# A change to a kernel

A Trainium2 kernel in raw Bass. Each change is traced through the code before it is run; then its result is given, and at the end why.

## The inputs

From the reference program:

~~~python
D_MODEL = 1024
BATCH = 1
SEQ = 512
DEPTH = 1
HG_HEADS = 8
HG_DK = 128
HG_DV = 128
HG_CHUNK = 64
RET_HEADS = 4
RET_DK = 256
RET_DV = 512
RET_CHUNK = 128
ROPE_BASE = 10000.0
PEER_HEADS = 8
PEER_NKEYS = 128
PEER_N_EXPERTS = PEER_NKEYS * PEER_NKEYS
PEER_QDIM = 256
PEER_HALF = PEER_QDIM // 2
PEER_TOPK = 16
PEER_BLOCK = 128
NORM_EPS = 1e-6
IN_SIZES = (HG_HEADS * HG_DK, HG_HEADS * HG_DK, HG_HEADS * HG_DV, HG_HEADS * HG_DV,
            RET_HEADS * RET_DK, RET_HEADS * RET_DK, RET_HEADS * RET_DV, RET_HEADS * RET_DV,
            D_MODEL, D_MODEL)
IN_WIDTH = (2 * HG_HEADS * HG_DK + 2 * HG_HEADS * HG_DV + 2 * RET_HEADS * RET_DK
            + 2 * RET_HEADS * RET_DV + 2 * D_MODEL)
CHUNK = 64
Q_BLOCK = 128
MIX = D_MODEL
W_LRU = MIX // 2
LRU_BLOCKS = 8
LRU_BW = W_LRU // LRU_BLOCKS
LRU_C = 8.0
CONV_A = 4
SB_HEADS = 4
SB_DH = MIX // 4 // SB_HEADS
SB_W = SB_HEADS * SB_DH
DF_HEADS = 4
DF_DV = MIX // 4 // DF_HEADS
DF_DQK = DF_DV // 2
CONV_FF = 3
def setup_inputs(seed=0):
    out = dict(first_inputs(seed))
    for name, value in second_inputs(seed + 1).items():
        if name != "x":
            out[name + "_2"] = value
    return out
def setup_inputs(seed=0):
    import zlib
    import numpy as np
    out = dict(_drawn_inputs(seed))
    spreads = {}
    factors = {'hg_norm_w': 3.133,
     'norm1_g_2': 3.236,
     'conv_a_b_2': 8.264,
     'b_rgate_2': 35.489,
     'b_igate_2': 33.208,
     'lam_k1_2': 8.0,
     'subln_g_2': 28.252,
     'norm2_g_2': 11.278,
     'conv_ff_b_2': 23.251,
     'final_g_2': 22.973}
    for name, (base, spread) in spreads.items():
        noise = np.random.default_rng([zlib.crc32(name.encode()), seed]).standard_normal(out[name].shape)
        drawn = base * np.exp(spread * noise) if base else spread * noise
        out[name] = __import__('jax').numpy.asarray(drawn.astype(out[name].dtype))
    for name, factor in factors.items():
        out[name] = (out[name] * factor).astype(out[name].dtype)
    return out
~~~

## The kernel

This version passes the check below. Parts that the changes do not touch are left out, as marked.

~~~python
import numpy as np
import concourse.bass as bass
from concourse import mybir
F32 = mybir.dt.float32
F32R = mybir.dt.float32r
U32 = mybir.dt.uint32
ACT = mybir.ActivationFunctionType
ALU = mybir.AluOpType
AX = mybir.AxisListType
P = 128
D = 1024
T = 512
KT = D // P
TT = T // P
EPS = 1e-6
HG_HEADS, HG_DK = 8, 128
RET_HEADS, RET_DK, RET_DV = 4, 256, 512
# ... lines 18 to 27 stand in the diff
FF = 2816
FF_TILES = FF // P
LAM_INIT = 0.8 - 0.6 * float(np.exp(-0.3 * 0))
LEVELS = [0, 64, 32, 16, 8, 4, 2, 1]
VEC = {}
_at = 0
for _name, _n in (("norm_mix", 8), ("bounds", 16), ("hg_norm", 8), ("norm_ffn", 8), ("final", 8),
# ... lines 35 to 40 left out
TAB = {}
# ... lines 42 to 51 left out
RAW = 4
class Count:
# ... lines 54 to 58 left out
    def due(self, sem, n=1, back=0):
        self.base[sem.name] = self.base.get(sem.name, 0) + n
        value = least = self.base[sem.name] - back
        for reg, deltas, first in self.loops:
            step = deltas.get(sem.name, 0)
            if step:
                value = value + reg * step
                least += step * first
        assert least >= 0 or isinstance(value, int), sem.name
        return max(value, 0) if isinstance(value, int) else value
    def once(self, body, *args):
        before = dict(self.base)
# ... lines 71 to 81 left out
    def repeat(self, n, body):
        self.once(body, 0)
        if n > 1:
            self.loop(1, n, body)
def build(nc, x, weights, vectors, tables, keys, lru_gates, out):
    top = nc.sbuf_base + (-nc.sbuf_base) % 64
    limit = nc.sbuf_usable_end
    def place(name, shape, at, dtype=F32):
        size = int(np.prod(shape[1:])) * 4
        assert top + at + size <= limit, (name, top + at + size, limit)
        return nc.alloc_sbuf_tensor_at(name, shape, dtype, offset=top + at)
    KB = 1024
    w_raw = place("w_raw", [P, RAW, 1024], 0)
    w_hi = place("w_hi", [P, 2, 1024], 16 * KB, F32R)
    w_lo = place("w_lo", [P, 2, 1024], 24 * KB, F32R)
    h_hi = place("h_hi", [P, KT, T], 32 * KB, F32R)
    h_lo = place("h_lo", [P, KT, T], 48 * KB, F32R)
    X0 = 64 * KB
    resid = place("resid", [P, KT, T], X0)
    SMALL = 80 * KB
# ... lines 102 to 107 stand in the diff
    vec = place("vec", [P, N_VEC], SMALL + 10 * KB + 832)
    TAB0 = SMALL + 10 * KB + 832 + 4 * N_VEC + (-4 * N_VEC) % 64
    tab = place("tab", [P, TAB["cos"][0]], TAB0)
    A0 = TAB0 + 4 * TAB["cos"][0]
    A0 += -A0 % 32
    def v(name, i=0, n=1):
        return vec[:, VEC[name][0] + i:VEC[name][0] + i + n]
# ... lines 115 to 143 left out
    ga = place("gate_a", [P, 8, T], A0 + 16 * KB)
    gb = place("gate_b", [P, 8, T], A0 + 32 * KB)
    or_hi = place("o_ret_hi", [P, 16, T], W0, F32R)
    or_lo = [place("o_ret_lo0", [P, 8, T], X0, F32R), place("o_ret_lo1", [P, 8, T], A0, F32R)]
# ... lines 148 to 154 stand in the diff
    S1 = A0 + 96 * KB
    top_s = place("top_s", [P, 16, TOPK], S1)
    top_u = place("top_u", [P, 16, TOPK], S1 + KB, U32)
    top_f = place("top_f", [P, 16, TOPK], S1 + 2 * KB)
    best_s = place("best_s", [P, PEER_HEADS, TOPK], S1 + 3 * KB)
    best_u = place("best_u", [P, CHOICES], S1 + 3 * KB + 512, U32)
    row_u = place("row_u", [P, 2, CHOICES], S1 + KB, U32)
    row_f = place("row_f", [P, 2, CHOICES], S1 + 4 * KB)
# ... lines 163 to 169 stand in the diff
    in2 = place("in2", [P, 16, T], A0)
    val2 = place("val2", [P, TT, 512], A0 + 32 * KB)
    mix_hi = place("mix_hi", [P, 8, T], A0 + 40 * KB, F32R)
    mix_lo = place("mix_lo", [P, 8, T], A0 + 56 * KB, F32R)
    B0 = A0 + 72 * KB
# ... lines 175 to 190 left out
    final = place("final", [P, KT, T], A0)
    bank = [nc.alloc_psum_tensor(f"bank{n}", [P, T], F32) for n in range(8)]
    gates = nc.dram_tensor("gates", (T // STAGED_TOKENS, NKEYS, NKEYS, STAGED_TOKENS), F32, kind="Internal").ap()
    def sem(name):
        return nc.alloc_semaphore(name)
# ... lines 196 to 201 left out
    distance_in, gates_out, out_done = (sem(n) for n in (
        "distance_in", "gates_out", "out_done"))
    hi_split, split_done, hot_gated = (sem(n) for n in (
        "hi_split", "split_done", "hot_gated"))
    tile_done, pair_used, sq_used, lev_done, far_done, o_done = (sem(n) for n in (
        "tile_done", "pair_used", "sq_used", "lev_done", "far_done", "o_done"))
    ret_s_done, ret_o_done, score_done, turned, batch_done, lru_gate_done = (sem(n) for n in (
# ... lines 209 to 211 left out
    acc_read_act, acc_read_dve, tok_read = (sem(n) for n in (
        "acc_read_act", "acc_read_dve", "tok_read"))
    act_step, sq_done, root_done, bounds_exp, logf_done, head_ready = (sem(n) for n in (
        "act_step", "sq_done", "root_done", "bounds_exp", "logf_done", "head_ready"))
    far_q_exp, lev_exp, att_far, o_read, rvh_ready, ret_o_read = (sem(n) for n in (
        "far_q_exp", "lev_exp", "att_far", "o_read", "rvh_ready", "ret_o_read"))
    score_read, scores_copied, best_exp, gate_read, ew_hi_ready, lam_exp = (sem(n) for n in (
        "score_read", "scores_copied", "best_exp", "gate_read", "ew_hi_ready", "lam_exp"))
    lam_ready, lru_gate_read, lru_decays, lru_root, lru_gelu, sb_ln = (sem(n) for n in (
        "lam_ready", "lru_gate_read", "lru_decays", "lru_root", "lru_gelu", "sb_ln"))
    sb_exp, df_exp, df_pt_read, df_o_read = (sem(n) for n in (
        "sb_exp", "df_exp", "df_pt_read", "df_o_read"))
    dve_step, eps_set, ones_set, h_ready, bounds_shifted, f_done = (sem(n) for n in (
# ... lines 225 to 230 stand in the diff
        "hot_ready", "weighted", "ew_ready", "x_added", "resid_ready", "lam_abs"))
    softplus_done, conv_done, lru_var, mixed_ready, sb_z_read, sb_sp_ready = (sem(n) for n in (
        "softplus_done", "conv_done", "lru_var", "mixed_ready", "sb_z_read", "sb_sp_ready"))
    sb_tail_read, sb_w_ready, sb_o_read, df_s_read, df_max, df_p_ready = (sem(n) for n in (
        "sb_tail_read", "sb_w_ready", "sb_o_read", "df_s_read", "df_max", "df_p_ready"))
    ff_silu, ff_ready, down_read, final_done = (sem(n) for n in (
        "ff_silu", "ff_ready", "down_read", "final_done"))
    START, at = {}, 0
    for name, n in STREAM:
        START[name] = at
        at += n
    START["end"] = at
    ACT_READ, at = {}, 0
# ... lines 244 to 249 left out
    def f32(t):
        return t.bitcast(F32)
# ... lines 252 to 254 left out
    def _(sp):
# ... lines 256 to 264 left out
        def load_run(first, n):
            def four(i):
# ... lines 267 to 290 left out
        def group(g):
            first = START["experts"] + g * (2 * GROUP)
            def four(i):
# ... lines 294 to 297 left out
            def four_values(i):
                for s in range(RAW):
                    load(first + GROUP + i * RAW + s, s)
            c.repeat(GROUP // RAW, four_values)
        c.once(group, 1)
        c.loop(2, NKEYS // GROUP, group)
        rest = N_STREAM - START["in_2"]
# ... lines 305 to 313 stand in the diff
        one_col = ones[:, 0:1]
        pool.wait_ge(ones_set, c.due(ones_set))
        def split(slot):
            pair = slot % 2
            pool.wait_ge(raw_loaded[slot], c.due(raw_loaded[slot], 16))
            pool.wait_ge(tile_done, c.due(tile_done, 1, back=2))
            nc.gpsimd.tensor_tensor(w_hi[:, pair, :], w_raw[:, slot, :], one_col.to_broadcast((P, 1024)), ALU.mult).then_inc(hi_split, 1)
            pool.wait_ge(hi_split, c.due(hi_split))
            nc.gpsimd.tensor_tensor(w_lo[:, pair, :], w_raw[:, slot, :], f32(w_hi[:, pair, :]), ALU.subtract).then_inc(split_done, 1)
            pool.wait_ge(split_done, c.due(split_done))
        def four(i):
            for s in range(RAW):
# ... lines 326 to 344 stand in the diff
    @block.tensor
    def _(pe):
        c = Count(pe, pe_passed)
        mm = nc.tensor.matmul
        def settle():
            pe.wait_ge(acc_read_act, c.due(acc_read_act, 0))
            pe.wait_ge(acc_read_dve, c.due(acc_read_dve, 0))
            pe.wait_ge(tok_read, c.due(tok_read, 0))
        def three(out_, hi, lo, rhs_hi, rhs_lo, first, last):
            mm(out_, hi, rhs_hi, start=first, stop=False)
            mm(out_, hi, rhs_lo, start=False, stop=False)
            return mm(out_, lo, rhs_hi, start=False, stop=last)
        def tile_fm(p, rhs_hi, rhs_lo, acc, first=True, last=True):
            pe.wait_ge(split_done, c.due(split_done))
            for k in range(KT):
                col = slice(k * P, (k + 1) * P)
                ins = three(acc, w_hi[:, p, col], w_lo[:, p, col], rhs_hi[:, k, :], rhs_lo[:, k, :],
                            first and k == 0, last and k == KT - 1)
            ins.then_inc(tile_done, 1)
        def tiles_fm(n, rhs_hi, rhs_lo, read):
            def two(i):
                for p in range(2):
                    pe.wait_ge(read, c.due(read, 1, back=2))
                    tile_fm(p, rhs_hi, rhs_lo, bank[p][:])
            c.repeat(n // 2, two)
# ... lines 370 to 375 stand in the diff
                pe.wait_ge(split_done, c.due(split_done))
                for k2 in range(2):
                    k = 2 * j + k2
                    col = slice(k2 * 512, k2 * 512 + 512)
                    for tt in range(TT):
                        tok = slice(tt * P, tt * P + P)
                        o = bank[2 + tt][:]
                        mm(o, h_hi[:, k, tok], w_hi[:, j % 2, col], start=k == 0, stop=False)
                        mm(o, h_hi[:, k, tok], w_lo[:, j % 2, col], start=False, stop=False)
                        ins = mm(o, h_lo[:, k, tok], w_hi[:, j % 2, col], start=False, stop=k == KT - 1)
                ins.then_inc(tile_done, 1)
        def dense_tm(groups):
            settle()
# ... lines 389 to 400 stand in the diff
            if part == 0:
                pe.wait_ge(acc_read_act, c.due(acc_read_act, 1, back=2))
                pe.wait_ge(split_done, c.due(split_done))
            for k in (2 * part, 2 * part + 1):
                col = slice(k * P, (k + 1) * P)
                ins = three(acc, w_hi[:, p, col], w_lo[:, p, col], h_hi[:, k, :], h_lo[:, k, :], k == 0, k == KT - 1)
            if part == 3:
                ins.then_inc(tile_done, 1)
        def hgrn_head(i, p):
            def level(lhs, rhs, l):
                pe.wait_ge(lev_read, c.due(lev_read, 1, back=2))
                for j in range(TT):
                    tok = slice(j * P, j * P + P)
                    ins = mm(bank[2 + l % 2][:, tok], lhs[:, tok], rhs[:, tok], start=j == 0, stop=j == TT - 1)
# ... lines 415 to 430 left out
            for j in range(TT):
                ins = mm(bank[6][:, j * P:T], head_v[p][:, j, :], att[:, j * 640:j * 640 + T - j * P], start=j == 0, stop=j == TT - 1)
# ... lines 433 to 445 left out
        def ret_head(i):
            pe.wait_ge(rot_ready, c.due(rot_ready))
            for j in range(TT):
                pe.wait_ge(ret_att, c.due(ret_att, 1, back=2))
                for k in range(2):
                    ins = mm(bank[2 + j % 2][:, 0:T - j * P], rot_k[:, k, j * P:j * P + P], rot_q[:, k, j * P:T],
# ... lines 452 to 456 left out
            for m in range(4):
                pe.wait_ge(ret_o_read, c.due(ret_o_read, 1, back=2))
                for j in range(TT):
                    ins = mm(bank[4 + m % 2][:, j * P:T], rvh[:, j, m * P:m * P + P], ratt[:, j * 512:j * 512 + T - j * P],
                             start=j == 0, stop=j == TT - 1)
                ins.then_inc(ret_o_done, 1)
            for m in range(4):
# ... lines 464 to 466 left out
                mm(bank[6][:], ones[:], sq[:, m % 2, :], start=m == 0, stop=m == 3).then_inc(sq_used, 1)
# ... lines 468 to 472 left out
        dense_fm(16, h_hi, h_lo, acc_read_act)
        pe.wait_ge(gated, c.due(gated, 16))
        settle()
        def two_deep(i):
            for n in range(2):
                pe.wait_ge(acc_read_dve, c.due(acc_read_dve, 1, back=2))
# ... lines 479 to 489 stand in the diff
            pe.wait_ge(score_read, c.due(score_read, 4, back=4))
            for n in range(16):
                ins = mm(bank[2 + n // 4][:, n % 4 * P:n % 4 * P + P], peer_q[:, n, tt * P:tt * P + P], sub_keys[:, n, :],
                         start=n % 4 == 0, stop=n % 4 == 3)
            ins.then_inc(score_done, 1)
        pe.wait_ge(score_read, c.due(score_read, 0))
        def turn():
            pe.wait_ge(chosen_done, c.due(chosen_done))
            for n in range(3):
# ... lines 499 to 515 stand in the diff
            gate_lot()
        tiles_fm(GROUP - sum(FIRST_KEYS), h_hi, h_lo, acc_read_act)
        pe.wait_ge(gate_read, c.due(gate_read, 0))
        def expert_values():
            for half in range(2):
                banks = [bank[(2 + half * 4 + m) % 8] for m in range(4)]
                pe.wait_ge(x_added, c.due(x_added, 4, back=8))
                pe.wait_ge(acc_read_act, c.due(acc_read_act, 0))
                def values(i, first, last):
                    for p in range(2):
                        pe.wait_ge(split_done, c.due(split_done))
                        for e in range(2):
                            pe.wait_ge(ew_ready, c.due(ew_ready))
                            for m in range(4):
                                col = slice(e * 512 + m * P, e * 512 + m * P + P)
                                ins = three(banks[m][:], w_hi[:, p, col], w_lo[:, p, col], ew_hi[:, e, :], ew_lo[:, e, :],
                                            first and p == 0 and e == 0, last and p == 1 and e == 1)
                            ins.then_inc(pair_used if e == 0 else tile_done, 1)
# ... lines 534 to 538 left out
        def group(g):
            pe.wait_ge(x_added, c.due(x_added, 0))
            dense_fm(GROUP, h_hi, h_lo, acc_read_act)
            expert_values()
        c.once(group, 1)
        c.loop(2, NKEYS // GROUP, group)
# ... lines 545 to 552 stand in the diff
            pe.wait_ge(lru_gate_read, c.due(lru_gate_read, 2, back=2))
            mm(bank[6][:], lru_w[:, n, :], lru[n % 2][:], start=True, stop=True)
            mm(bank[7][:], lru_w[:, 4 + n, :], lru[n % 2][:], start=True, stop=True).then_inc(lru_gate_done, 1)
            tiles_fm(2, h_hi, h_lo, acc_read_act)
        dense_tm(1)
        settle()
# ... lines 559 to 568 left out
        def sb_tails(h):
            pe.wait_ge(sb_sp_ready, c.due(sb_sp_ready, TT))
            for j in range(TT):
                pe.wait_ge(sb_tail_read, c.due(sb_tail_read, 1, back=2))
                acc = bank[j % 2]
                for j2 in range(j, TT):
                    ins = mm(acc[:, (j2 - j) * P:T - j * P], t_("later") if j2 == j else ones[:], sbw[:, j2, 0:T - j2 * P],
                             start=j2 == j, stop=j2 == TT - 1)
                ins.then_inc(sb_tail_done, 1)
        def sb_out(h):
# ... lines 579 to 581 left out
            for j in range(TT):
                ins = mm(bank[6][head_row(h), j * P:T], val2[:, j, h * 64:h * 64 + 64], sbw[:, j, 0:T - j * P],
# ... lines 584 to 591 left out
        def df_turn(h, i):
            pe.wait_ge(df_p_ready, c.due(df_p_ready))
            pe.wait_ge(df_pt_read, c.due(df_pt_read, 1, back=1))
            for j in range(i + 1):
                ins = nc.tensor.transpose(bank[4][:, j * P:j * P + P], dfp[:, j * P:j * P + P], t_("identity"))
            ins.then_inc(df_pt_done, 1)
        def df_out(h):
# ... lines 599 to 601 left out
            for j in range(TT):
                ins = mm(bank[7][head_row(h), j * P:T], val2[:, j, 256 + h * 64:256 + h * 64 + 64], dfpt[:, j, j * P:T],
# ... lines 604 to 608 left out
        for h in range(SB_HEADS):
# ... lines 610 to 618 left out
            df_logits(h, 3)
            df_turn(h, 2)
            sb_out(h)
# ... lines 622 to 632 stand in the diff
            for p in range(2):
                pe.wait_ge(split_done, c.due(split_done))
                for n in range(KT):
                    col = slice(n * P, n * P + P)
                    ins = three(bank[n][:], w_hi[:, p, col], w_lo[:, p, col], one(ff_hi, i * 2 + p), one(ff_lo, i * 2 + p),
                                first and p == 0, last and p == 1)
                ins.then_inc(tile_done, 1)
# ... lines 640 to 646 left out
    def _(act):
        c = Count(act, act_passed)
        fn = nc.scalar.activation
        def fn_at(*args, **kw):
            c.alone()
            return fn(*args, **kw)
        def evac(n, where, func=ACT.Copy, scale=1.0, first=0):
            def two(i):
                for p in range(2):
                    act.wait_ge(tile_done, c.due(tile_done))
                    fn_at(one(where, i * 2 + (first + p)), bank[p][:], func, scale=scale).then_inc(acc_read_act, 1)
            c.repeat(n // 2, two)
        def evac_tm(groups, where):
            def group(g):
                act.wait_ge(tile_done, c.due(tile_done, 4))
                for tt in range(TT):
# ... lines 663 to 679 stand in the diff
        evac(8, hk, ACT.Sigmoid)
        evac(8, hq_, ACT.Copy, HG_DK ** -0.5)
        evac_tm(2, hv)
        act.wait_ge(f_done, c.due(f_done))
        fn(hb[:], hb[:], ACT.Ln).then_inc(logf_done, 1)
        act.wait_ge(logf_done, c.due(logf_done))
        act.wait_ge(decay_done, c.due(decay_done, HG_HEADS))
        def head_copies(i, p):
            fn_at(head_k[p][:], one(hk, i), ACT.Copy).then_inc(head_ready, 1)
            fn_at(head_v[p][:], hv[:, :, bass.ds(i * 128, 128)], ACT.Copy).then_inc(head_ready, 1)
# ... lines 690 to 768 left out
        def silu(n):
            def two(i):
                for p in range(2):
                    act.wait_ge(tile_done, c.due(tile_done))
                    act.wait_ge(gated, c.due(gated, 1, back=2))
                    fn(sq[:, p, :], bank[p][:], ACT.Silu).then_inc(acc_read_act, 1)
            c.repeat(n // 2, two)
        silu(8)
        act.wait_ge(tile_done, c.due(tile_done, 8))
        silu(16)
        act.wait_ge(gated, c.due(gated, 0))
        act.dma_start(sub_keys[:], keys).then_inc(keys_in, 16)
# ... lines 781 to 788 stand in the diff
            for n in range(4):
                fn(scores[:, tt, n * 4:n * 4 + 4, :].rearrange("p a n -> p (a n)"), bank[2 + n][:], ACT.Copy).then_inc(score_read, 1)
        def shares():
            act.wait_ge(best_shifted, c.due(best_shifted))
# ... lines 793 to 817 stand in the diff
        def expert_values():
            for half in range(2):
                def values(i):
                    if half == 0:
                        act.wait_ge(weighted, c.due(weighted, 4))
                    for p in range(2):
                        for e in range(2):
                            if e == 0:
                                act.wait_ge(pair_used, c.due(pair_used, 1, back=1))
                            else:
                                act.wait_ge(tile_done, c.due(tile_done, 1, back=1))
                            fn_at(ew_hi[:, e, :], one(expert_w, i * 4 + p * 2 + e), ACT.Copy).then_inc(ew_hi_ready, 1)
                c.repeat(GROUP // 4, values)
            act.wait_ge(ew_ready, c.due(ew_ready, 2 * GROUP))
        expert_values()
        def group(g):
            evac(GROUP, expert_w, ACT.Gelu_apprx_tanh)
            expert_values()
        c.once(group, 1)
        c.loop(2, NKEYS // GROUP, group)
# ... lines 838 to 847 stand in the diff
        act.wait_ge(softplus_done, c.due(softplus_done))
        fn(tiny[:, 58:60], tiny[:, 56:58], ACT.Exp).then_inc(lam_ready, 1)
        act.wait_ge(lam_ready, c.due(lam_ready))
        evac(8, in2)
        act.wait_ge(acc_read_act, ACT_READ["in_2"] + 8)
        for n in range(LRU_TILES):
            fn(in2[:, 4 + n, :], in2[:, 4 + n, :], ACT.Gelu_apprx_tanh).then_inc(lru_gelu, 1)
        for n in range(LRU_TILES):
            act.wait_ge(mixed_ready, c.due(mixed_ready, 1, back=1))
            act.wait_ge(lru_gate_done, c.due(lru_gate_done))
            fn(lru[2][:], bank[6][:], ACT.Sigmoid, bias=v("b_r", n)).then_inc(lru_gate_read, 1)
# ... lines 859 to 904 left out
        for h in range(SB_HEADS):
# ... lines 906 to 915 left out
            df_turned(1)
            df_exps(3)
            df_turned(2)
# ... lines 919 to 934 stand in the diff
        ve = nc.vector
        tt_ = ve.tensor_tensor
        ts = ve.tensor_scalar
        stt = ve.scalar_tensor_tensor
        def pair(hi, lo, value, done):
            ve.tensor_copy(hi, value).then_inc(dve_step, 1)
            dve.wait_ge(dve_step, c.due(dve_step))
            tt_(lo, value, f32(hi), ALU.subtract).then_inc(done, 1)
            dve.wait_ge(done, c.due(done))
        def inverse_root():
            dve.wait_ge(root_done, c.due(root_done))
            ve.reciprocal(rstd[:], rstd[:]).then_inc(dve_step, 1)
# ... lines 947 to 956 stand in the diff
        dve.wait_ge(ones_set, c.due(ones_set))
        dve.wait_ge(consts_in, c.due(consts_in, 32))
        b0, b1 = v("bounds", 0, 8), v("bounds", 8, 8)
        tt_(tiny[:, 16:24], b0, b1, ALU.max).then_inc(dve_step, 1)
        dve.wait_ge(dve_step, c.due(dve_step))
        tt_(tiny[:, 0:8], b0, tiny[:, 16:24], ALU.subtract).then_inc(dve_step, 1)
        dve.wait_ge(dve_step, c.due(dve_step))
        tt_(tiny[:, 8:16], b1, tiny[:, 16:24], ALU.subtract).then_inc(bounds_shifted, 1)
# ... lines 965 to 1138 left out
        def to_residual(n):
            def two(i):
                for p in range(2):
                    dve.wait_ge(tile_done, c.due(tile_done))
                    r = one(resid, i * 2 + p)
                    tt_(r, r, bank[p][:], ALU.add).then_inc(acc_read_dve, 1)
                    dve.wait_ge(acc_read_dve, c.due(acc_read_dve))
# ... lines 1146 to 1149 left out
        def best16(rows):
# ... lines 1151 to 1159 left out
            for values, top, index in rows:
                ve.max(top[:, 8:16], values).then_inc(dve_step, 1)
            dve.wait_ge(dve_step, c.due(dve_step, len(rows)))
            for values, top, index in rows:
                ve.max_index(index[:, 8:16], top[:, 8:16], values).then_inc(dve_step, 1)
            dve.wait_ge(dve_step, c.due(dve_step, len(rows)))
        def choose_halves(tt):
            dve.wait_ge(score_read, c.due(score_read, 4))
            best16([(scores[:, tt, n, :], top_s[:, n, :], top_u[:, n, :]) for n in range(16)])
            ve.tensor_copy(top_f[:], top_u[:]).then_inc(dve_step, 1)
# ... lines 1170 to 1177 stand in the diff
            ts(row_u[:, 0, :], best_u[:], 4, None, ALU.logical_shift_right).then_inc(dve_step, 1)
            ts(row_u[:, 1, :], best_u[:], 15, None, ALU.bitwise_and).then_inc(dve_step, 1)
            dve.wait_ge(dve_step, c.due(dve_step, 3))
            tt_(best_s[:], best_s[:], denom[:, 0, :].unsqueeze(2).to_broadcast((P, PEER_HEADS, TOPK)), ALU.subtract).then_inc(best_shifted, 1)
            ve.tensor_copy(row_f[:], row_u[:]).then_inc(dve_step, 1)
# ... lines 1183 to 1216 stand in the diff
            tt = lot // LOTS
            if lot % LOTS == 0:
                dve.wait_ge(turned, c.due(turned))
                if tt:
                    dve.wait_ge(hot_gated, c.due(hot_gated, P // TOKENS_PER_BATCH))
                else:
                    dve.wait_ge(score_read, c.due(score_read, 0) + 4 * (TT - 1))
                ve.tensor_copy(chosen_t[:], bank[6][:, 0:3 * P].rearrange("p (a n) -> p a n", n=P)).then_inc(dve_step, 1)
# ... lines 1225 to 1232 left out
        c.base[tile_done.name] = START["experts"]
# ... lines 1234 to 1257 left out
        def group(g):
            c.repeat(GROUP // 4, weigh)
            dve.wait_ge(weighted, c.due(weighted, GROUP))
            dve.wait_ge(tile_done, c.due(tile_done, GROUP))
            for half in range(2):
                c.repeat(GROUP // 4, low_parts)
                add_values(half)
        c.once(group, 1)
        c.loop(2, NKEYS // GROUP, group)
        dve.wait_ge(x_added, c.due(x_added, 8 * (NKEYS // GROUP)))
# ... lines 1268 to 1274 stand in the diff
        dve.wait_ge(dve_step, c.due(dve_step))
        tt_(z, z, lam, ALU.min).then_inc(lam_abs, 1)
        dve.wait_ge(lam_abs, c.due(lam_abs))
        dve.wait_ge(lam_exp, c.due(lam_exp))
        ts(z2, u, 2.0, None, ALU.add).then_inc(dve_step, 1)
        dve.wait_ge(dve_step, c.due(dve_step))
        ve.reciprocal(z2, z2).then_inc(dve_step, 1)
# ... lines 1282 to 1436 left out
        def ff(i):
            for p in range(2):
# ... lines 1439 to 1445 left out
                ts(y, acc[:], w[2], b, ALU.mult, ALU.add).then_inc(dve_step, 1)
                dve.wait_ge(dve_step, c.due(dve_step))
                stt(y[:, 1:T], acc[:, 0:T - 1], w[1], y[:, 1:T], ALU.mult, ALU.add).then_inc(dve_step, 1)
                dve.wait_ge(dve_step, c.due(dve_step))
                stt(y[:, 2:T], acc[:, 0:T - 2], w[0], y[:, 2:T], ALU.mult, ALU.add).then_inc(acc_read_dve, 1)
                dve.wait_ge(acc_read_dve, c.due(acc_read_dve))
            dve.wait_ge(ff_silu, c.due(ff_silu, 0))
            tt_(tmp[:, 0, :], act_g[:, 0, :], conv[:, 1, :], ALU.mult).then_inc(dve_step, 1)
            dve.wait_ge(dve_step, c.due(dve_step))
            pair(one(ff_hi, i), one(ff_lo, i), tmp[:, 0, :], ff_ready)
        c.repeat(FF_TILES, ff)
# ... lines 1457 to 1467 stand in the diff
    tab = np.zeros((P, N_TAB), f)
    def put(name, value):
        tab[:, TAB[name][0]:TAB[name][0] + TAB[name][1]] = value
# ... lines 1471 to 1496 left out
def kernel(**inputs):
# ... lines 1498 to 1510 left out
    at = np.cumsum([0, 1024, 1024, 1024, 1024, 1024, 1024, 2048, 2048, 1024, 1024])
    hq, hf, hi, hg, rq, rk, rv, rg, gate_a, gate_b = (w_in[:, at[n]:at[n + 1]] for n in range(10))
    w2 = a["w_in_2"][0]
    at = np.cumsum([0, 512, 512, 256, 256, 256, 256, 256, 256])
    xa, ya, sq, sk, sv, dq, dk, dv = (w2[:, at[n]:at[n + 1]] for n in range(8))
# ... lines 1516 to 1518 left out
    experts = np.concatenate([u_tiles, v_tiles], axis=1).reshape(-1, P, 1024)
# ... lines 1520 to 1536 left out
        np.broadcast_to(lam_qk, (P, 128))], axis=1)
# ... lines 1538 to 1558 left out
~~~

## The check

Each version is built for the chip and then run in the instruction-level simulator with its race detector on. The run must end, and the outputs must be finite and agree with the reference within bounds. A version can fail by a data race, a semaphore race, a deadlock, NaN or inf, wrong values, a read of memory that it has not written, or a refusal by the build. The simulator fills memory that was never written with NaN and refuses most reads of bytes that still belong to an earlier tile.

## Change 1, to the kernel above

~~~diff
--- before.py
+++ after.py
@@ -18,10 +18,12 @@
 PEER_HEADS, TOPK, NKEYS = 8, 16, 128
 CHOICES = PEER_HEADS * TOPK
 GROUP = 32
-FIRST_KEYS = (8, 4, 4, 4, 0, 4)
-TOKENS_PER_BATCH = 8
+FIRST_KEYS = (10, 2, 6, 2, 4, 0, 4, 0)
+TOKENS_PER_BATCH = 4
+HOTS = 4
 STAGED_TOKENS = 64
 LOTS = P // STAGED_TOKENS
+LOT_BATCHES = STAGED_TOKENS // TOKENS_PER_BATCH
 LRU_TILES = 4
 SB_HEADS, SB_DH = 4, 64
 DF_HEADS, DF_DV, DF_DQK = 4, 64, 32
@@ -102,6 +104,7 @@
     rstd = place("rstd", [P, T], SMALL)
     sq = place("sq", [P, 2, T], SMALL + 2 * KB)
     tmp = place("tmp", [P, 2, T], SMALL + 6 * KB)
+    normed_x = place("normed_x", [P, 4, T], SMALL + 2 * KB)
     ones = place("ones", [P, P], SMALL + 10 * KB)
     eps = place("eps", [P, 1], SMALL + 10 * KB + 512)
     tiny = place("tiny", [P, 64], SMALL + 10 * KB + 576)
@@ -148,7 +151,7 @@
     expert_w = place("expert_w", [P, GROUP, T], A0)
     scores = place("scores", [P, TT, 16, NKEYS], A0 + 24 * KB)
     sub_keys = place("sub_keys", [P, 16, NKEYS], A0 + 56 * KB)
-    hot1 = place("hot1", [P, 2, TOKENS_PER_BATCH, NKEYS], A0 + 56 * KB)
+    hot1 = place("hot1", [P, HOTS, TOKENS_PER_BATCH, NKEYS], A0 + 56 * KB)
     peer_q = place("peer_q", [P, 16, T], A0 + 64 * KB)
     stage = place("gate_stage", [P, NKEYS, STAGED_TOKENS], A0 + 64 * KB)
     cand = place("cand", [P, PEER_HEADS, TOPK * TOPK], SMALL + 2 * KB)
@@ -163,7 +166,7 @@
     chosen = place("chosen", [P, 3, CHOICES], S1 + 5 * KB)
     denom = place("denom", [P, 2, PEER_HEADS], S1 + 6 * KB + 512)
     chosen_t = place("chosen_t", [P, 3, P], S1 + 6 * KB + 576)
-    hot2 = place("hot2", [P, 2, TOKENS_PER_BATCH, NKEYS], S1 + 8 * KB + 64)
+    hot2 = place("hot2", [P, HOTS, TOKENS_PER_BATCH, NKEYS], S1 + 8 * KB + 64)
     g_in = place("gates_in", [P, 4, T], A0 + 64 * KB)
     ew_hi = place("ew_hi", [P, 2, T], A0 + 72 * KB, F32R)
     ew_lo = place("ew_lo", [P, 2, T], A0 + 76 * KB, F32R)
@@ -225,6 +228,8 @@
         "dve_step", "eps_set", "ones_set", "h_ready", "bounds_shifted", "f_done"))
     decay_done, far_e_ready, lev_diff, far_ready, lev_ready, lev_read = (sem(n) for n in (
         "decay_done", "far_e_ready", "lev_diff", "far_ready", "lev_ready", "lev_read"))
+    halves_done, norm_scaled = sem("halves_done"), sem("norm_scaled")
+    norm_hi = sem("norm_hi")
     rot_ready, ret_att, normed, gated, chosen_done, best_shifted = (sem(n) for n in (
         "rot_ready", "ret_att", "normed", "gated", "chosen_done", "best_shifted"))
     hot_ready, weighted, ew_ready, x_added, resid_ready, lam_abs = (sem(n) for n in (
@@ -305,9 +310,10 @@
         load_run(START["in_2"], rest - rest % RAW)
         for s in range(rest % RAW):
             load(N_STREAM - rest % RAW + s, s)
-        sp.wait_ge(final_done, c.due(final_done, KT))
-        sp.dma_start(out, final[:]).then_inc(out_done, 16)
-        sp.wait_ge(out_done, 16)
+        for k in range(0, KT, 2):
+            sp.wait_ge(final_done, c.due(final_done, 2))
+            sp.dma_start(out[:, k:k + 2, :], final[:, k:k + 2, :]).then_inc(out_done, 16)
+        sp.wait_ge(out_done, 16 * KT // 2)
     @block.gpsimd
     def _(pool):
         c = Count(pool, pool_passed)
@@ -326,19 +332,22 @@
                 split(s)
         c.repeat(START["experts"] // RAW, four)
         def gate_lot(lot):
-            def two(i):
-                for p in range(2):
+            def batches(i):
+                for p in range(HOTS):
                     pool.wait_ge(hot_ready, c.due(hot_ready, 2))
-                    at = bass.ds((lot % LOTS) * STAGED_TOKENS + (i * 2 + p) * TOKENS_PER_BATCH, TOKENS_PER_BATCH)
+                    at = bass.ds((lot % LOTS) * STAGED_TOKENS + (i * HOTS + p) * TOKENS_PER_BATCH, TOKENS_PER_BATCH)
                     gate = chosen_t[:, 2, at]
                     nc.gpsimd.tensor_tensor(hot1[:, p], hot1[:, p], gate.unsqueeze(2).to_broadcast((P, TOKENS_PER_BATCH, NKEYS)),
                                             ALU.mult).then_inc(hot_gated, 1)
-            c.repeat(STAGED_TOKENS // TOKENS_PER_BATCH // 2, two)
+            c.repeat(LOT_BATCHES // HOTS, batches)
+        tile = START["experts"]
         for lot in range(TT * LOTS):
-            if lot < len(FIRST_KEYS) and FIRST_KEYS[lot]:
-                c.repeat(FIRST_KEYS[lot] // RAW, four)
+            for n in range(FIRST_KEYS[lot]):
+                split((tile + n) % RAW)
+            tile += FIRST_KEYS[lot]
             gate_lot(lot)
         rest = N_STREAM - START["experts"] - sum(FIRST_KEYS)
+        assert tile % RAW == 0
         c.repeat(rest // RAW, four)
         for s in range(rest % RAW):
             split(s)
@@ -370,6 +379,33 @@
         def dense_fm(n, rhs_hi, rhs_lo, read):
             settle()
             tiles_fm(n, rhs_hi, rhs_lo, read)
+        def first_two(rhs_hi, rhs_lo, read, ready):
+            settle()
+            pe.wait_ge(read, c.due(read, 2, back=2))
+            pe.wait_ge(split_done, c.due(split_done, 2))
+            for k in range(KT):
+                ready(k)
+                col = slice(k * P, (k + 1) * P)
+                for p in range(2):
+                    ins = three(bank[p][:], w_hi[:, p, col], w_lo[:, p, col], rhs_hi[:, k, :], rhs_lo[:, k, :], k == 0, k == KT - 1)
+                    if k == KT - 1:
+                        ins.then_inc(tile_done, 1)
+        def h_part(k):
+            pe.wait_ge(h_ready, c.due(h_ready))
+        def fresh_fm(n, read):
+            first_two(h_hi, h_lo, read, h_part)
+            tiles_fm(n - 2, h_hi, h_lo, read)
+        def square_sum(k):
+            pe.wait_ge(sq_done, c.due(sq_done))
+            mm(bank[7][:], ones[:], sq[:, k % 2, :], start=k == 0, stop=k == KT - 1).then_inc(sq_used, 1)
+        def residual_fm(rhs_hi, rhs_lo, ready):
+            first_two(rhs_hi, rhs_lo, acc_read_dve, ready)
+            for n in range(2, KT):
+                pe.wait_ge(acc_read_dve, c.due(acc_read_dve, 1, back=2))
+                tile_fm(n % 2, rhs_hi, rhs_lo, bank[n % 2][:])
+                square_sum(n - 2)
+            square_sum(KT - 2)
+            square_sum(KT - 1)
         def group_tm():
             pe.wait_ge(tok_read, c.due(tok_read, TT, back=TT))
             for j in range(4):
@@ -389,12 +425,10 @@
             c.repeat(groups, lambda g: group_tm())
         def norm():
             for k in range(KT):
-                pe.wait_ge(sq_done, c.due(sq_done))
-                mm(bank[7][:], ones[:], sq[:, k % 2, :], start=k == 0, stop=k == KT - 1).then_inc(sq_used, 1)
+                square_sum(k)
         pe.wait_ge(ones_set, c.due(ones_set))
         norm()
-        pe.wait_ge(h_ready, c.due(h_ready, KT))
-        dense_fm(16, h_hi, h_lo, acc_read_act)
+        fresh_fm(16, acc_read_act)
         dense_tm(2)
         settle()
         def tile_part(p, acc, part):
@@ -479,11 +513,8 @@
                 tile_fm(0, or_hi[:, 0:8, :], or_lo[0], bank[n][:], last=False)
                 tile_fm(1, or_hi[:, 8:16, :], or_lo[1], bank[n][:], first=False)
         c.repeat(4, two_deep)
-        pe.wait_ge(h_ready, c.due(h_ready, KT))
-        dense_fm(8, h_hi, h_lo, acc_read_dve)
-        norm()
-        pe.wait_ge(h_ready, c.due(h_ready, KT))
-        dense_fm(16, h_hi, h_lo, acc_read_act)
+        residual_fm(h_hi, h_lo, h_part)
+        fresh_fm(16, acc_read_act)
         settle()
         pe.wait_ge(keys_in, c.due(keys_in, 16))
         for tt in range(TT):
@@ -499,17 +530,17 @@
                 ins = nc.tensor.transpose(bank[6][:, n * P:n * P + P], chosen[:, n, :], t_("identity"))
             ins.then_inc(turned, 1)
         def gate_lot():
-            def two(i):
-                for p in range(2):
+            def batches(i):
+                for p in range(HOTS):
                     pe.wait_ge(hot_gated, c.due(hot_gated))
-                    pe.wait_ge(gate_read, c.due(gate_read, 2, back=4))
+                    pe.wait_ge(gate_read, c.due(gate_read, 1, back=HOTS))
                     for t in range(TOKENS_PER_BATCH):
-                        ins = mm(bank[2 + 2 * p + t // 4][:, t % 4 * P:t % 4 * P + P], hot2[:, p, t, :], hot1[:, p, t, :],
-                                 start=t % 4 == 0, stop=t % 4 == 3)
+                        ins = mm(bank[2 + p][:, t * P:t * P + P], hot2[:, p, t, :], hot1[:, p, t, :],
+                                 start=t == 0, stop=t == TOKENS_PER_BATCH - 1)
                     ins.then_inc(batch_done, 1)
-            c.repeat(STAGED_TOKENS // TOKENS_PER_BATCH // 2, two)
+            c.repeat(LOT_BATCHES // HOTS, batches)
         for lot in range(TT * LOTS):
-            if lot < len(FIRST_KEYS) and FIRST_KEYS[lot]:
+            if FIRST_KEYS[lot]:
                 tiles_fm(FIRST_KEYS[lot], h_hi, h_lo, acc_read_act)
             if lot % LOTS == 0:
                 turn()
@@ -545,8 +576,7 @@
         pe.wait_ge(x_added, c.due(x_added, 0))
         norm()
         norm()
-        pe.wait_ge(h_ready, c.due(h_ready, KT))
-        dense_fm(8, h_hi, h_lo, acc_read_act)
+        fresh_fm(8, acc_read_act)
         pe.wait_ge(lru_in, c.due(lru_in, 16))
         for n in range(LRU_TILES):
             pe.wait_ge(conv_done, c.due(conv_done))
@@ -622,11 +652,13 @@
             df_turn(h, 3)
             df_out(h)
         df_squares(1)
-        pe.wait_ge(mixed_ready, c.due(mixed_ready, 6))
-        dense_fm(8, mix_hi, mix_lo, acc_read_dve)
-        norm()
-        pe.wait_ge(h_ready, c.due(h_ready, KT))
-        dense_fm(2 * FF_TILES, h_hi, h_lo, acc_read_dve)
+        def mixed_part(k):
+            if k in (4, 5):
+                pe.wait_ge(sb_o_read, c.due(sb_o_read, 0) - 1 + (k - 4))
+            else:
+                pe.wait_ge(mixed_ready, c.due(mixed_ready))
+        residual_fm(mix_hi, mix_lo, mixed_part)
+        fresh_fm(2 * FF_TILES, acc_read_dve)
         settle()
         pe.wait_ge(ff_ready, c.due(ff_ready, FF_TILES))
         def down(i, first, last):
@@ -663,17 +695,22 @@
                     fn_at(where[:, tt, bass.ds(g * 512, 512)], bank[2 + tt][:], ACT.Copy).then_inc(tok_read, 1)
                     act.wait_ge(tok_read, c.due(tok_read))
             c.repeat(groups, group)
-        def norm(src, width=D):
+        def norm(each=None):
             for k in range(KT):
+                if each:
+                    act.wait_ge(each, c.due(each))
                 act.wait_ge(sq_used, c.due(sq_used, 1, back=2))
-                fn(sq[:, k % 2, :], src[:, k, :], ACT.Square).then_inc(sq_done, 1)
-                act.wait_ge(sq_done, c.due(sq_done))
+                fn(sq[:, k % 2, :], resid[:, k, :], ACT.Square).then_inc(sq_done, 1)
             act.wait_ge(sq_used, c.due(sq_used, 0))
             fn(rstd[:], bank[7][:], ACT.Sqrt, scale=1.0 / D, bias=eps[:]).then_inc(root_done, 1)
-            act.wait_ge(root_done, c.due(root_done))
+        def norm_parts():
+            for k in range(KT):
+                act.wait_ge(norm_scaled, c.due(norm_scaled))
+                fn(h_hi[:, k, :], normed_x[:, k % 4, :], ACT.Copy).then_inc(norm_hi, 1)
         act.wait_ge(x_in, c.due(x_in, 16))
         act.wait_ge(eps_set, c.due(eps_set))
-        norm(resid)
+        norm()
+        norm_parts()
         act.wait_ge(bounds_shifted, c.due(bounds_shifted))
         fn(tiny[:, 0:16], tiny[:, 0:16], ACT.Exp).then_inc(bounds_exp, 1)
         act.wait_ge(bounds_exp, c.due(bounds_exp))
@@ -781,8 +818,9 @@
         act.wait_ge(tile_done, c.due(tile_done, 16))
         act.dma_start(resid[:], x).then_inc(x_in, 16)
         act.wait_ge(tile_done, c.due(tile_done, 8))
-        act.wait_ge(acc_read_dve, c.due(acc_read_dve, 24))
-        norm(resid)
+        act.wait_ge(acc_read_dve, c.due(acc_read_dve, 16))
+        norm(acc_read_dve)
+        norm_parts()
         evac(16, peer_q)
         for tt in range(TT):
             act.wait_ge(score_done, c.due(score_done))
@@ -793,25 +831,30 @@
             fn(best_s[:], best_s[:], ACT.Exp).then_inc(best_exp, 1)
         def staged(lot):
             act.wait_ge(gates_out, c.due(gates_out, 16, back=16))
-            def two(i):
-                for p in range(2):
+            def batches(i):
+                for p in range(HOTS):
                     act.wait_ge(batch_done, c.due(batch_done))
-                    for b in range(2):
-                        t0 = i * (2 * TOKENS_PER_BATCH) + p * TOKENS_PER_BATCH + 4 * b
-                        fn_at(stage[:, :, bass.ds(t0, 4)].rearrange("p k t -> p t k"),
-                              bank[2 + 2 * p + b][:].rearrange("p (t k) -> p t k", k=NKEYS), ACT.Copy).then_inc(gate_read, 1)
-            c.repeat(STAGED_TOKENS // TOKENS_PER_BATCH // 2, two)
-            act.wait_ge(gate_read, c.due(gate_read, 2 * STAGED_TOKENS // TOKENS_PER_BATCH))
+                    t0 = (i * HOTS + p) * TOKENS_PER_BATCH
+                    fn_at(stage[:, :, bass.ds(t0, TOKENS_PER_BATCH)].rearrange("p k t -> p t k"),
+                          bank[2 + p][:].rearrange("p (t k) -> p t k", k=NKEYS), ACT.Copy).then_inc(gate_read, 1)
+            c.repeat(LOT_BATCHES // HOTS, batches)
+            act.wait_ge(gate_read, c.due(gate_read, LOT_BATCHES))
             act.dma_start(gates[lot:lot + 1, :, :, :].rearrange("b k a t -> k (b a t)"),
                           stage[:].rearrange("p a t -> p (a t)")).then_inc(gates_out, 16)
         tile = 0
         for lot in range(TT * LOTS):
-            if lot < len(FIRST_KEYS) and FIRST_KEYS[lot]:
-                evac(FIRST_KEYS[lot], expert_w, ACT.Gelu_apprx_tanh, first=tile)
-                tile += FIRST_KEYS[lot]
+            first = FIRST_KEYS[lot] // 2 if lot == 0 else FIRST_KEYS[lot]
+            first -= first % 2
             if lot % LOTS == 0:
+                act.wait_ge(halves_done, c.due(halves_done))
+            for n in ((first, FIRST_KEYS[lot] - first) if lot == 0 else (FIRST_KEYS[lot],)):
+                if n:
+                    evac(n, expert_w, ACT.Gelu_apprx_tanh, first=tile)
+                tile += n
+                if lot == 0 and n == first:
+                    shares()
+            if lot and lot % LOTS == 0:
                 shares()
-                act.wait_ge(chosen_done, c.due(chosen_done))
             staged(lot)
         evac(GROUP - tile, expert_w, ACT.Gelu_apprx_tanh, first=tile)
         act.wait_ge(gates_out, c.due(gates_out, 0))
@@ -838,10 +881,10 @@
         act.wait_ge(tile_done, c.due(tile_done, 0))
         act.dma_start(lru_w[:], lru_gates).then_inc(lru_in, 16)
         act.dma_start(distance[:], tables[:, TAB["distance"][0]:TAB["distance"][0] + T]).then_inc(distance_in, 16)
-        act.wait_ge(x_added, c.due(x_added, 8 * (NKEYS // GROUP)))
-        norm(resid)
-        act.wait_ge(resid_ready, c.due(resid_ready, KT))
-        norm(resid)
+        act.wait_ge(x_added, c.due(x_added, KT * (NKEYS // GROUP - 1)))
+        norm(x_added)
+        norm(resid_ready)
+        norm_parts()
         act.wait_ge(lam_abs, c.due(lam_abs))
         fn(tiny[:, 0:4], tiny[:, 4:8], ACT.Exp).then_inc(lam_exp, 1)
         act.wait_ge(lam_exp, c.due(lam_exp))
@@ -919,16 +962,15 @@
             df_turned(3)
         df_squares(1)
         df_root()
-        act.wait_ge(acc_read_dve, c.due(acc_read_dve, 8))
-        norm(resid)
+        norm(acc_read_dve)
+        norm_parts()
         def ff(i):
             act.wait_ge(acc_read_dve, c.due(acc_read_dve, 2))
             act.wait_ge(ff_ready, c.due(ff_ready, 1, back=1))
             fn(act_g[:, 0, :], conv[:, 0, :], ACT.Silu).then_inc(ff_silu, 1)
             act.wait_ge(ff_silu, c.due(ff_silu))
         c.repeat(FF_TILES, ff)
-        act.wait_ge(down_read, c.due(down_read, KT))
-        norm(resid)
+        norm(down_read)
     @block.vector
     def _(dve):
         c = Count(dve, dve_passed)
@@ -947,10 +989,18 @@
             dve.wait_ge(dve_step, c.due(dve_step))
         def normed_pair(gain):
             inverse_root()
+            def scale(k):
+                stt(normed_x[:, k % 4, :], resid[:, k, :], v(gain, k), rstd[:], ALU.mult, ALU.mult).then_inc(norm_scaled, 1)
+            for k in range(3):
+                scale(k)
             for k in range(KT):
-                stt(tmp[:, k % 2, :], resid[:, k, :], v(gain, k), rstd[:], ALU.mult, ALU.mult).then_inc(dve_step, 1)
-                dve.wait_ge(dve_step, c.due(dve_step))
-                pair(h_hi[:, k, :], h_lo[:, k, :], tmp[:, k % 2, :], h_ready)
+                dve.wait_ge(norm_hi, c.due(norm_hi))
+                tt_(h_lo[:, k, :], normed_x[:, k % 4, :], f32(h_hi[:, k, :]), ALU.subtract).then_inc(h_ready, 1)
+                if k + 3 < KT:
+                    if k:
+                        dve.wait_ge(h_ready, c.due(h_ready))
+                    scale(k + 3)
+            dve.wait_ge(h_ready, c.due(h_ready, 4))
         ve.memset(eps[:], EPS).then_inc(eps_set, 1)
         dve.wait_ge(eps_set, c.due(eps_set))
         ve.memset(ones[:], 1.0).then_inc(ones_set, 1)
@@ -1170,8 +1220,9 @@
             by_half = top_s[:].rearrange("p (h two) r -> p two h r", two=2)
             shape = (P, PEER_HEADS, TOPK, TOPK)
             tt_(cand[:].rearrange("p h (a b) -> p h a b", b=TOPK), by_half[:, 0].unsqueeze(3).to_broadcast(shape),
-                by_half[:, 1].unsqueeze(2).to_broadcast(shape), ALU.add).then_inc(dve_step, 1)
-            dve.wait_ge(dve_step, c.due(dve_step, 2))
+                by_half[:, 1].unsqueeze(2).to_broadcast(shape), ALU.add).then_inc(halves_done, 1)
+            dve.wait_ge(dve_step, c.due(dve_step))
+            dve.wait_ge(halves_done, c.due(halves_done))
         def choose(tt):
             best16([(cand[:, h, :], best_s[:, h, :], best_u[:, h * TOPK:h * TOPK + TOPK]) for h in range(PEER_HEADS)])
             ve.tensor_copy(denom[:, 0, :], best_s[:, :, 0]).then_inc(dve_step, 1)
@@ -1183,34 +1234,34 @@
             dve.wait_ge(dve_step, c.due(dve_step))
             keys_by_half = top_f[:].rearrange("p (h two) r -> p two h r", two=2)
             shape = (P, PEER_HEADS, TOPK, TOPK)
-            pick = [scores[:, tt, :, :].rearrange("p a n -> p (a n)"), cand[:].rearrange("p h n -> p (h n)")]
+            pick = cand[:].rearrange("p h n -> p (h n)")
             for n in range(2):
-                tt_(pick[n].rearrange("p (c r) -> p c r", r=TOPK), row_f[:, n, :].unsqueeze(2).to_broadcast((P, CHOICES, TOPK)),
+                p3 = pick.rearrange("p (c r) -> p c r", r=TOPK)
+                p4 = pick.rearrange("p (h k r) -> p h k r", k=TOPK, r=TOPK)
+                tt_(p3, row_f[:, n, :].unsqueeze(2).to_broadcast((P, CHOICES, TOPK)),
                     t_("iota16").unsqueeze(1).to_broadcast((P, CHOICES, TOPK)), ALU.is_equal).then_inc(dve_step, 1)
-            dve.wait_ge(dve_step, c.due(dve_step, 2))
-            for n in range(2):
-                p4 = pick[n].rearrange("p (h k r) -> p h k r", k=TOPK, r=TOPK)
+                dve.wait_ge(dve_step, c.due(dve_step))
                 tt_(p4, p4, keys_by_half[:, n].unsqueeze(2).to_broadcast(shape), ALU.mult).then_inc(dve_step, 1)
-            dve.wait_ge(dve_step, c.due(dve_step, 2))
-            for n in range(2):
-                ve.tensor_reduce(chosen[:, n, :], pick[n].rearrange("p (c r) -> p c r", r=TOPK), AX.X, ALU.add).then_inc(dve_step, 1)
+                dve.wait_ge(dve_step, c.due(dve_step))
+                ve.tensor_reduce(chosen[:, n, :], p3, AX.X, ALU.add).then_inc(dve_step, 1)
+                dve.wait_ge(dve_step, c.due(dve_step))
             dve.wait_ge(best_exp, c.due(best_exp))
             ve.tensor_reduce(denom[:, 0, :], best_s[:], AX.X, ALU.add).then_inc(dve_step, 1)
-            dve.wait_ge(dve_step, c.due(dve_step, 3))
+            dve.wait_ge(dve_step, c.due(dve_step))
             ve.reciprocal(denom[:, 1, :], denom[:, 0, :]).then_inc(dve_step, 1)
             dve.wait_ge(dve_step, c.due(dve_step))
             tt_(chosen[:, 2, :].rearrange("p (h k) -> p h k", k=TOPK), best_s[:],
                 denom[:, 1, :].unsqueeze(2).to_broadcast((P, PEER_HEADS, TOPK)), ALU.mult).then_inc(chosen_done, 1)
         def one_hots(lot):
-            def two(i):
-                for p in range(2):
-                    dve.wait_ge(batch_done, c.due(batch_done, 1, back=2))
-                    at = bass.ds((lot % LOTS) * STAGED_TOKENS + (i * 2 + p) * TOKENS_PER_BATCH, TOKENS_PER_BATCH)
+            def batches(i):
+                for p in range(HOTS):
+                    dve.wait_ge(batch_done, c.due(batch_done, 1, back=HOTS))
+                    at = bass.ds((lot % LOTS) * STAGED_TOKENS + (i * HOTS + p) * TOKENS_PER_BATCH, TOKENS_PER_BATCH)
                     big = (P, TOKENS_PER_BATCH, NKEYS)
                     for key, hot in ((1, hot2), (0, hot1)):
                         tt_(hot[:, p], chosen_t[:, key, at].unsqueeze(2).to_broadcast(big),
                             t_("iota128").unsqueeze(1).to_broadcast(big), ALU.is_equal).then_inc(hot_ready, 1)
-            c.repeat(STAGED_TOKENS // TOKENS_PER_BATCH // 2, two)
+            c.repeat(LOT_BATCHES // HOTS, batches)
         choose_halves(0)
         choose(0)
         for lot in range(TT * LOTS):
@@ -1268,7 +1319,7 @@
         inverse_root()
         for k in range(KT):
             stt(resid[:, k, :], resid[:, k, :], v("final", k), rstd[:], ALU.mult, ALU.mult).then_inc(resid_ready, 1)
-            dve.wait_ge(resid_ready, c.due(resid_ready))
+        dve.wait_ge(resid_ready, c.due(resid_ready, KT))
         normed_pair("norm1")
         lam, u, z, z2, s = v("lam", 0, 4), tiny[:, 0:4], tiny[:, 4:8], tiny[:, 8:12], tiny[:, 12:16]
         ts(z, lam, -1.0, None, ALU.mult).then_inc(dve_step, 1)
@@ -1457,11 +1508,9 @@
         dve.wait_ge(tile_done, c.due(tile_done, FF_TILES))
         for n in range(KT):
             tt_(resid[:, n, :], resid[:, n, :], bank[n][:], ALU.add).then_inc(down_read, 1)
-            dve.wait_ge(down_read, c.due(down_read))
         inverse_root()
         for k in range(KT):
             stt(final[:, k, :], resid[:, k, :], v("final2", k), rstd[:], ALU.mult, ALU.mult).then_inc(final_done, 1)
-            dve.wait_ge(final_done, c.due(final_done))
     block.__exit__(None, None, None)
 def tables_of_shapes():
     f = np.float32
~~~

### Trace

1. The hunks, in order.
- Constants: `FIRST_KEYS` has 8 entries, `TOKENS_PER_BATCH` is 4, `HOTS` 4, `LOT_BATCHES` 16.
- Placement: `normed_x` lies over `sq` and `tmp`; `hot1` and `hot2` become 4 slots of 4 tokens.
- Semaphores: `halves_done`, `norm_scaled`, `norm_hi` are added.
- SP: the output leaves in four DMAs, one per two `final_done`.
- Pool: lots take four slots per trip, and splits follow `tile`.
- PE: `first_two`, `fresh_fm`, `square_sum`, `residual_fm`; per-slice `h_ready` waits; gate batches in banks 2 to 5; `mixed_part`.
- ACT: `norm(each)`, `norm_parts`, the retention residual waits, `staged`, the `shares` order, the last norms.
- DVE: `normed_pair`, `halves_done`, one `pick` buffer, `one_hots`, fewer waits at the end.

2. Space and shapes. `normed_x` is 4*512*4 = 8 KB from SMALL + 2 KB, so it ends at SMALL + 10 KB, where `ones` begins. `hot1` goes from 2*8*128*4 = 8 KB to 4*4*128*4 = 8 KB, unchanged, and `hot2` likewise. `sum(FIRST_KEYS)` is 10+2+6+2+4+0+4+0 = 28; `TT * LOTS` is 8, so every index exists. `tile % RAW` holds because 28 % 4 == 0 if `START["experts"]` is a multiple of 4, which the passing `START["experts"] // RAW` implies. Nothing here is refused.

3. Does the `normed_x` ring overwrite a live slot? `scale(0..2)` fill slots 0 to 2 after `inverse_root`, hence after `root_done` and after all `sq_used`. At k=0, `scale(3)` fills slot 3. At k=1 the wait is `h_ready` +1, then `scale(4)` rewrites slot 0, whose ACT reader was met by the k=0 `norm_hi` wait and whose DVE reader by this `h_ready`. At k=4, `h_ready` +4, and `scale(7)` rewrites slot 3, read at k=3. The tail `c.due(h_ready, 4)` reaches 8. ACT writes `h_hi[:, k]` only after `norm_scaled`, which lies behind `sq_used`, and PE matmuls complete in order, so earlier readers of `h_hi` are done. The ring holds.

4. First fresh pass: `fresh_fm(16, acc_read_act)`. `first_two` waits for two splits. Pool's `c.due(tile_done, 1, back=2)` lets it split two tiles ahead, so both pairs fill without a `tile_done`. For each k PE waits for one `h_ready`, then feeds banks 0 and 1, one accumulation group per bank. At k=7 both signal `tile_done`. Then `tiles_fm(14)` continues. No cycle here: `norm_parts` on ACT precedes any evacuation and depends only on DVE.

5. The retention residual on PE: `c.repeat(4, two_deep)`, then `residual_fm(h_hi, h_lo, h_part)`. `two_deep` runs 4 trips, two values of n, two `tile_fm` calls: 16 `tile_done`. `residual_fm` gives tiles 0 and 1 in `first_two`, then for n=2: wait `acc_read_dve`, `tile_fm(0, ...)`, `square_sum(0)`. `square_sum` begins with `pe.wait_ge(sq_done, c.due(sq_done))`. The PE stream cannot reach tile 3 before that wait is met.

6. Who meets it? `sq_done` for this norm comes from ACT's `norm(acc_read_dve)`. The ACT lines in front of it are:
`act.wait_ge(tile_done, c.due(tile_done, 16))`
`act.dma_start(resid[:], x).then_inc(x_in, 16)`
`act.wait_ge(tile_done, c.due(tile_done, 8))`
`act.wait_ge(acc_read_dve, c.due(acc_read_dve, 16))`
The third is a context line, so it stayed. The question is which eight tiles it names.

7. Count from a common point. Let B be the `tile_done` value after PE's `dense_fm(16, h_hi, h_lo, acc_read_act)`, matched on ACT by `silu(16)`. PE: `two_deep` takes it to B+16, `residual_fm` to B+24, the query tiles begin at B+25. ACT: wait B+16, start the `x` DMA, wait B+24, norm, then `evac(16, peer_q)` whose first wait is B+25. The count also checks backwards: if ACT's base were eight lower, `evac` in the passing kernel would read a bank before its query tile. So the retained wait asks for all eight output-projection tiles.

8. Run both sides. PE tiles 0 and 1 finish: B+18. Tile 2 waits for `acc_read_dve` with back=2, which DVE meets after adding tile 0; tile 2 finishes: B+19. PE now waits for the first `sq_done` of this norm. ACT waits for B+24 and has issued no Square. Five tiles are missing, all behind PE's wait. DVE can add tiles 0 to 2 and then waits for the fourth. Pool can split ahead only until its `tile_done` bound. In the passing version PE issued all eight tiles and then `norm()`, so the same ACT wait was harmless.

9. Could a surplus `sq_done` release PE? Every ACT `norm` produces 8 and every PE norm consumes 8, and the initial norm is fully consumed. The uses of `sq` in the HGRN and retention parts are partly in lines left out, but those are untouched and the passing count matched exactly; a surplus would have let PE read `sq` before its Square in the passing code. `Silu` writes to `sq` increment `acc_read_act`, not `sq_done`. The wait is not released.

10. The reduced `acc_read_dve` count: 16 plus eight single waits in `norm` makes 24, as before. It correctly streams per tile, but it stands behind the B+24 wait and does not help.

11. The other residual: before `norm(acc_read_dve)` after `df_root()` no printed `tile_done` wait remains, so `residual_fm(mix_hi, ...)` interleaves freely. `mixed_part` takes six `mixed_ready` and two `sb_o_read` values; the producers of the latter are left out.

12. Expert part. Batches of 4 tokens fill one 2 KiB bank, 2+p, with one start and one stop; `turn` uses bank 6. `gate_read` back=4 and `batch_done` back=4 match four slots. `expert_w` tiles 0 to 11 end at A0 + 24 KB, below `scores`. Lot 2 writes tiles 12 to 17, up to A0 + 36 KB, inside `scores` of tt 0 and 1, after the second `halves_done`. Tiles 18 to 19 finish tt 1; tiles 20 to 23 lie in tt 2 after the third; tiles 24 to 27 in tt 3 after the fourth. `choose` now uses only `cand`. In lot 0 ACT evacuates 4 tiles, does `shares`, then 6; both counts are even.

13. Tail. `norm(resid_ready)` waits for each of eight slices, so ACT's rewrite of `rstd` follows the last reader. `x_added` is 8*3 plus eight singles = 32, as before. The output DMAs total 4*16 = 64, the value waited for.

14. Weighing. The cycle of step 8 uses only counted waits and does not depend on timing: PE needs ACT's first Square, ACT needs PE's eighth tile. It is met before the expert and second-layer changes, and the earlier parts (steps 3, 4) showed no race. The forecast is a hang in the retention output projection.

Verdict before the run: it deadlocks (chance of passing: 4 in 100).

### Result

The version deadlocked.

~~~text
DeadlockException: Deadlock detected!
simulate(): machine quiescent with 10 timeline(s) still parked — deadlock:
  Core 0: PE waits for ACT, ACT waits for PE.
  The program has branches, so an instruction said to be still to come may never run.
  Core 0: PE is stuck at I-4134 (Matmult, kernel.py:400): sq_done (Sem147) is 32 and must be >= 33. ACT I-9550 (Activation, kernel.py:703) would add 1, but comes 2 instructions after I-9548, where ACT is stuck; 41 more instructions would add to it.
  Core 0: ACT is stuck at I-9548 (EventSemaphore, just before kernel.py:703): tile_done (Sem125) is 123 and must be >= 128. PE I-4160 (Matmult, kernel.py:365) would add 1, but comes 25 instructions after I-4134, where PE is stuck; 116 more instructions would add to it.
  Core 0: DVE is stuck at I-16454 (FusedRegOps, just before kernel.py:1194): tile_done (Sem125) is 123 and must be >= 124. PE I-4160 (Matmult, kernel.py:365) would add 1, but comes 25 instructions after I-4134, where PE is stuck; 116 more instructions would add to it.
  Core 0: PL is stuck at I-987 (TensorTensor, kernel.py:326): tile_done (Sem125) is 123 and must be >= 124. PE I-4160 (Matmult, kernel.py:365) would add 1, but comes 25 instructions after I-4134, where PE is stuck; 116 more instructions would add to it.
  Core 0: SP is stuck at I-16098 (FusedRegOps, just before kernel.py:269): split_done (Sem123) is 125 and must be >= 126. PL I-983 (TensorTensor, kernel.py:328) adds 1 on each pass of its loop, a
~~~

## Trying a fix

Steps 6 to 8 found this fault. PE waits for `sq_done` 33 at 32; ACT waits for `tile_done` 128 at 123, which is B+24 with B = 104. The retained eight-tile wait must follow `norm(acc_read_dve)`, keeping its count for `evac(16, peer_q)`.

~~~diff
--- before.py
+++ after.py
@@ -818,7 +818,7 @@
         act.wait_ge(tile_done, c.due(tile_done, 16))
         act.dma_start(resid[:], x).then_inc(x_in, 16)
-        act.wait_ge(tile_done, c.due(tile_done, 8))
         act.wait_ge(acc_read_dve, c.due(acc_read_dve, 16))
         norm(acc_read_dve)
+        act.wait_ge(tile_done, c.due(tile_done, 8))
         norm_parts()
         evac(16, peer_q)
~~~

Each Square now needs only its own `acc_read_dve`, so PE can pass `square_sum(0)` and finish the eight tiles. The moved wait is met by then and still advances the base by eight, so `evac(16, peer_q)` starts at B+25. The risk is a later fault that the hang hid: the last `norm(down_read)` uses bank 7 while DVE may still read it, unless a left-out PE line waits, which is likely. Chance of passing: 74 in 100.

The patched version passed the check.

The run confirms that the cycle is gone and, in the simulator, that no second fault hid behind it; no chip ran it. This cures the fault and gives up no part of the change. "needs only its own `acc_read_dve`" is too narrow: each Square also waits for `sq_used` with `back=2`. The forecast guessed at a left-out PE wait; the pass shows no bank 7 fault but not which line prevents it.

## Why change 1 failed

Each engine runs its own stream, so two waits can never be met when the increment that each needs stands behind the other; the rule comes from the code. Before the change PE issued all eight tiles ahead of `norm()`, which protected ACT's retained wait. A chip would hang as well: the Trainium skill's "Debugging Trainium Hangs" lists an unsatisfiable set of semaphore waits as a hang cause (not run).

The trace in hindsight. Steps 6 to 8 decided it, by setting ACT's retained wait at B+24 against PE's B+19. DVE's wait for 124 fits step 8's "waits for the fourth".

Step 9 rested partly on left-out lines about `sq`. The value 32 against 33 settles that no surplus `sq_done` existed. Step 2's alignment of `START["experts"]` follows from the pass of the first kernel, not from the floor division alone: with a remainder, Pool would have split fewer than `N_STREAM` tiles. The count agrees: 128 plus 16 query tiles gives 144, a multiple of 4. The pass of the patched version supports steps 3, 11, 12 and 13 in the simulator, though the producers of `sb_o_read` stay unprinted.

To carry over. When one engine's loop is changed to interleave its work with a partner's results, recount every wait the partner passes before each result that the loop now needs. A retained wait for the whole batch, harmless when the batch came first, can close a cycle.
